# A change to a kernel

A Trainium2 kernel in raw Bass. Each change is traced through the code before it is run; then its result is given, and at the end why.

## The inputs

From the reference program:

~~~python
D_MODEL = 2048
BATCH = 1
SEQ = 128
DEPTH = 1
DEC_BATCH = 1
DEC_SEQ = 512
PAST_LEN = 128
GRID_W = 64
N_MOD = 6
EPS = 1e-6
DN_HEADS = 8
DN_DK = 128
DN_DV = 128
DN_CHUNK = 64
CONV_K = 3
QK_W = DN_HEADS * DN_DK
V_W = DN_HEADS * DN_DV
GM_GROUPS = 8
GM_CH = 128
GM_WIDTH = GM_GROUPS * GM_CH
GM_CHUNK = 128
N_IN = 2 * QK_W + 2 * V_W + 4 * DN_HEADS + 2 * GM_WIDTH + 2 * D_MODEL
PEER_HEADS = 8
PEER_NKEYS = 128
PEER_EXPERTS = PEER_NKEYS * PEER_NKEYS
PEER_DKEY = 256
PEER_TOPK = 16
PEER_TOKEN_BLOCK = 128
kernel_name = "hybrid_deltanet_gmlp_peer_diffusion_step"
_drawn_inputs = setup_inputs
def setup_inputs(seed: int = 0) -> dict:
    key = jax.random.key(seed)
    ks = jax.random.split(key, 32)
    f32 = jnp.float32
    L, D = DEPTH, D_MODEL
    nrm = lambda k, shape, scale: jax.random.normal(k, shape, f32) * scale
    dt = jnp.exp(jax.random.uniform(ks[11], (L, 2, DN_HEADS), f32, np.log(1e-3), np.log(1e-1)))
    return {
        'x_prompt': nrm(ks[0], (BATCH, SEQ, D), 1.0),
        'x_sample': nrm(ks[1], (DEC_BATCH, DEC_SEQ, D), 1.0),
        'state_delta': nrm(ks[2], (DEC_BATCH, DEPTH, 2, DN_HEADS, DN_DK, DN_DV), DN_DK ** -0.5),
        'c': nrm(ks[3], (DEC_BATCH, D), 1.0),
        'c_ctx': nrm(ks[4], (D,), 1.0),
        'w_mod': nrm(ks[5], (L, D, N_MOD * D), D ** -0.5),
        'b_mod': nrm(ks[6], (L, N_MOD * D), 0.02),
        'norm_mix': 1.0 + nrm(ks[7], (L, D), 0.02),
        'w_in': nrm(ks[8], (L, D, N_IN), D ** -0.5),
        'conv_w': nrm(ks[9], (L, CONV_K, 2 * QK_W + V_W), CONV_K ** -0.5),
        'dn_a_log': jnp.log(jax.random.uniform(ks[10], (L, 2, DN_HEADS), f32, 1.0, 16.0)),
        'dn_dt_bias': dt + jnp.log(-jnp.expm1(-dt)),
        'dn_norm': 1.0 + nrm(ks[12], (L, DN_DV), 0.02),
        'gm_norm': 1.0 + nrm(ks[13], (L, GM_WIDTH), 0.02),
        'gm_w_s': nrm(ks[14], (L, GM_GROUPS, GM_CHUNK, GM_CHUNK), GM_CHUNK ** -0.5),
        'gm_b_s': 1.0 + nrm(ks[15], (L, GM_GROUPS, GM_CHUNK), 0.02),
        'w_branch_a': nrm(ks[16], (L, V_W, D), V_W ** -0.5),
        'w_branch_b': nrm(ks[17], (L, GM_WIDTH, D), GM_WIDTH ** -0.5),
        'w_out': nrm(ks[18], (L, D, D), D ** -0.5),
        'norm_ffn': 1.0 + nrm(ks[19], (L, D), 0.02),
        'peer_w_query': nrm(ks[20], (L, D, PEER_HEADS, PEER_DKEY), D ** -0.5),
        'peer_sub_keys': nrm(ks[21], (L, PEER_HEADS, 2, PEER_NKEYS, PEER_DKEY // 2), (PEER_DKEY // 2) ** -0.5),
        'peer_u': nrm(ks[22], (L, PEER_EXPERTS, D), D ** -0.5),
        'peer_v': nrm(ks[23], (L, PEER_EXPERTS, D), PEER_HEADS ** -0.5),
        'norm_final': 1.0 + nrm(ks[24], (D,), 0.02),
    }
def setup_inputs(seed=0):
    import zlib
    import numpy as np
    out = dict(_drawn_inputs(seed))
    spreads = {}
    factors = {'dn_norm': 22.505,
     'gm_norm': 20.016,
     'gm_b_s': 22.832,
     'norm_ffn': 10.89,
     'norm_final': 8.146}
    for name, (base, spread) in spreads.items():
        noise = np.random.default_rng([zlib.crc32(name.encode()), seed]).standard_normal(out[name].shape)
        drawn = base * np.exp(spread * noise) if base else spread * noise
        out[name] = __import__('jax').numpy.asarray(drawn.astype(out[name].dtype))
    for name, factor in factors.items():
        out[name] = (out[name] * factor).astype(out[name].dtype)
    return out
~~~

## The kernel

This version passes the check below. Parts that the changes do not touch are left out, as marked.

~~~python
import math
from contextlib import ExitStack
import numpy as np
import concourse.bass as bass
from concourse import mybir
from concourse.alu_op_type import AluOpType as ALU
ACT = mybir.ActivationFunctionType
AX_X = mybir.AxisListType.X
F32 = mybir.dt.float32
I32 = mybir.dt.int32
U32 = mybir.dt.uint32
P = 128
D = 2048
KD = D // P
# ... lines 15 to 17 left out
H = 8
HD = H * P
# ... lines 20 to 25 left out
LEVELS = 7
# ... lines 27 to 36 left out
DENSE = 224
# ... lines 38 to 40 left out
TOKENS = 8
# ... lines 42 to 48 left out
        self.engine, self.sem, self.count = engine, sem, 0
# ... lines 50 to 57 left out
def after(e, sem, n):
    if n > 0:
        e.wait_ge(sem, n)
def wide(ap, n):
    return ap.unsqueeze(2).to_broadcast([P, ap.shape[1], n])
def over(ap, n):
    return ap.unsqueeze(1).to_broadcast([P, n, ap.shape[1]])
RING, E, HL, C, DD, BG, ARENA = 0, 8192, 12288, 20480, 32768, 41216, 50176
def allocate(nc, ctx):
# ... lines 67 to 84 left out
    t.log_decay = sb("log_decay", [NB, 2 * H])
    t.beg = sb("beg", [NB, 2 * H])
    t.g = sb("g", [NB, 2 * H])
    t.stat = sb("stat", [64])
    t.ps = ctx.enter_context(nc.psum_tensor("ps", [P, 8, COL], F32))
# ... lines 90 to 103 left out
    t.tile_done = t.sem("tile_done")
    t.tiles = 0
# ... lines 106 to 117 left out
    t.rows, t.issued, t.held = 0, 0, 0
# ... lines 119 to 122 left out
    for g, first, nb in ((c, 0, 1), (l, 1, 4), (p, 1, 1), (r, 2, 3)):
        g.cond, g.first, g.nb, g.nt, g.ctx = min(first, 1), first, nb, nb * P, first == 0
# ... lines 125 to 148 left out
    c.more, l.more = C + 3072, BG
# ... lines 150 to 187 left out
def tile_done(e, t, n):
    e.wait_ge(t.tile_done, t.tiles + n + 1)
# ... lines 190 to 257 left out
def mod_store(pool, t, n):
    pool.wait_ge(t.mod_row, n + 1)
    pool.dma_start(t.mod_rows[:, n * COL:(n + 1) * COL], t.mod_line).then_inc(t.mod_out[n % 2], 16)
def mod_feed(pool, t, a, m, store=True):
    if m + 3 < 4 * M_REST:
        mod_load(pool, t, a, m + 3)
    n = m // 4
    if m % 4 == 2:
        after(pool, t.mod_row, n - 1)
        pool.dma_start(t.mod_bias[n % 2], a["b_mod"][:, (n + M_FIRST) * COL:(n + M_FIRST + 1) * COL]
                       .partition_broadcast(2)).then_inc(t.mod_bias_in[n % 2], 16)
    if m % 4 == 3 and n and store:
        mod_store(pool, t, n - 1)
def take(t, counts, slots, base=0, extra=()):
    t.ids = [*range(base, base + slots), *extra]
    out, t.slots, t.held = [], len(t.ids), t.rows
    for n in counts:
        n = min(n, ROWS - t.rows)
        out.append(range(t.rows, t.rows + n))
        t.rows += n
    for e in range(max(t.held, t.issued), t.rows):
        place_row(t, e, t.ids[(e - t.held) % t.slots])
    return out
# ... lines 281 to 330 left out
def use_rows(dve, nc, t, rows):
    for e in rows:
        slot, full, landed = t.place[e]
        dve.wait_ge(full, landed)
        if turns(t, e):
            weigh(dve, nc, t, e)
        use_row(dve, nc, t, e, slot)
# ... lines 338 to 343 left out
def modulation(nc, t, a, block):
    groups = M_FIRST
    tiles = 4 * groups
# ... lines 347 to 372 left out
    def _(act):
# ... lines 374 to 411 left out
        nc.scalar.activation(t.gate_const[:, 0:16], t.gate_const[:, 0:16], ACT.Exp).then_inc(t.init, 1)
    @block.tensor
    def _(pe):
# ... lines 415 to 430 left out
        for n in range(groups):
            after(pe, copied, n - 1)
            for kq in range(4):
                tile_full(pe, t, 4 * n + kq)
                mm = modulate(pe, t.ps[:, n % 2, :], t, 4 * kq, tile_slot(t, 4 * n + kq), kq == 0, kq == 3)
                mm.then_inc(t.tile_done, 1)
# ... lines 437 to 442 left out
    def _(dve):
# ... lines 444 to 472 left out
        for i, out in ((0, t.shift1), (1, t.scale1)):
            nc.vector.tensor_tensor(out[:], t.ps[:, 2, 2 * KD * i:2 * KD * (i + 1)].rearrange("p (k c) -> p k c", c=2),
                                    wide(bias[:, KD * i:KD * (i + 1)], 2), ALU.add).then_inc(biased, 1)
# ... lines 476 to 479 left out
def mixer_input(nc, t, a, block):
# ... lines 481 to 484 left out
    first = (0, 4, 6, 2)
# ... lines 486 to 500 left out
    def _(pe):
        pe.wait_ge(t.normed_done, NB)
        for k in range(KD):
# ... lines 504 to 507 left out
            for b in range(NB):
                out = t.ps[:, first[k % 4], (b - 1) * P:b * P] if b else t.ps[:, first[k % 4] + 1, 0:P]
                mm = pe.transpose(out, x[b][:, k * P:(k + 1) * P], t.ident[:])
            mm.then_inc(turned, 1)
# ... lines 512 to 524 stand in the diff
    q, ks = g.heads[:, 0:8, 0:P], g.heads[:, 8:16, 0:P]
    gate = lambda ap, h, w=1: ap[:, g.first, h:h + w]
    d.first = 20
    def bank(i):
        return t.ps[:, i, :].rearrange("p (h n) -> p h n", h=4)
    def banks(i):
        return t.ps[:, i:i + 2, :].rearrange("p u (h n) -> p (u h) n", h=4)
    def half(ap, u):
        return ap[:, 4 * u:4 * u + 4]
    def on_tensor(pe, n):
        if n == 19:
            pe.wait_ge(t.heads_done, 2 * H)
            pe.wait_ge(t.norm_step, 4 * H)
            pe.wait_ge(t.gates, 10)
# ... lines 539 to 549 left out
        if n == 22:
# ... lines 551 to 553 left out
            mm.then_inc(s["mt_ps"], 1)
    def on_vector(dve, n):
        if n == 20:
            dve.wait_ge(t.masks_in, 16)
            dve.wait_ge(s["er_done"], 1)
# ... lines 559 to 565 left out
            nc.vector.tensor_tensor(tail, banks(4)[:, :, P - 1], gate(t.log_decay, 0, 8),
                                    ALU.subtract).then_inc(s["diff_done"], 1)
        if n == 21:
            dve.wait_ge(s["gram_ps"], 2)
            for u in range(2):
                dve.wait_ge(s["exp_done"], 2 * u + 1)
                for h in range(4 * u, 4 * u + 4):
                    ins = nc.vector.scalar_tensor_tensor(
                        out=m_[:, h], in0=bank(6 + h // 4)[:, h % 4], scalar=gate(t.beta, h), in1=m_[:, h],
                        op0=ALU.mult, op1=ALU.mult)
            ins.then_inc(made, 1)
            dve.wait_ge(made, 1)
            nc.vector.tensor_tensor(m_, m_, over(t.ident[:], H), ALU.add).then_inc(s["m_done"], 1)
# ... lines 579 to 584 stand in the diff
            dve.wait_ge(s["mt_copied"], 2)
            nc.vector.tensor_tensor(xt, mt, over(nmask[:, 1, 0], H), ALU.mult).then_inc(s["x_done"], 1)
    def on_scalar(act, n, used):
        if n == 19:
            act.wait_ge(t.rows_used, used)
            act.wait_ge(s["decay_ps"], 1)
            nc.scalar.activation(qd, banks(4), ACT.Exp).then_inc(s["er_done"], 1)
        if n == 20:
            for u in range(2):
                for i, (ap, scale) in enumerate(((m_, -1.0), (qk, 1.0))):
                    act.wait_ge(s["diff_done"], 2 * u + i + 1)
                    nc.scalar.activation(half(ap, u), half(ap, u), ACT.Exp, scale=scale).then_inc(s["exp_done"], 1)
            act.wait_ge(s["diff_done"], 5)
            nc.scalar.activation(tail, tail, ACT.Exp).then_inc(s["exp_done"], 1)
# ... lines 599 to 604 stand in the diff
def qkv(nc, t, a, g, block):
    nt, nb, ctx = g.nt, g.nb, g.ctx
# ... lines 607 to 612 left out
    blocks = slice(g.first, g.first + nb)
    beta, log_decay, beg, gl = (x[:, blocks, :] for x in (t.beta, t.log_decay, t.beg, t.g))
    consts_in, conv_step, psum_read, silu_done, sq_done, norm_ps, norm_step, qk_done, gates_ps, gates = (
        t.sem("qk_" + n) for n in ("consts_in", "conv_step", "psum_read", "silu_done", "sq_done", "norm_ps", "norm_step",
                                   "qk_done", "gates_ps", "gates"))
    masks_in = t.sem("qk_masks_in")
    t.heads_done, t.values_done, t.columns_read, t.gates, t.masks_in = qk_done, silu_done, psum_read, gates, masks_in
    tiles, normed = 3 * H, 2 * H
    head = None if ctx else first_batch(nc, t, g)
    t.head, t.norm_step = head, norm_step
# ... lines 623 to 629 stand in the diff
    @block.sync
    def _(sp):
# ... lines 632 to 634 left out
        for n in range(4, tiles):
            load_tile(sp, t, a["w_qkv"], n, n)
            if n == 16:
                sp.dma_start(g.d(4096, 2304), a["c_masks"]).then_inc(masks_in, 16)
    @block.gpsimd
# ... lines 640 to 646 stand in the diff
                    nc.gpsimd.tensor_tensor(heads[:, n - 1, :], s[(n - 1) % 2], norm, ALU.mult).then_inc(qk_done, 1)
                if n == 0:
                    pool.wait_ge(t.index_done, 2)
                gather_until(pool, nc, t, a, min(behind[n].stop + (6 if n < head.first - 1 else 2), t.rows))
    @block.tensor
    def _(pe):
# ... lines 653 to 669 left out
        def gate_rows():
            pe.wait_ge(gates, 1)
# ... lines 672 to 675 left out
        def cumsums():
            pe.wait_ge(gates, 7)
# ... lines 678 to 683 left out
        for n in range(tiles):
# ... lines 685 to 689 left out
            project(pe, t.ps[:, n % 4, 0:nt], tile_slot(t, n), h).then_inc(t.tile_done, 1)
# ... lines 691 to 707 left out
    def _(dve):
# ... lines 709 to 726 left out
        def last_product():
            dve.wait_ge(gates, 9)
            nc.vector.tensor_tensor(beg, beg, beta, ALU.mult).then_inc(gates, 1)
        for n in range(tiles):
# ... lines 731 to 741 left out
            if n == q + 2:
                dve.wait_ge(gates_ps, 2)
                nc.vector.tensor_tensor(beg, raw[:, :, 16:32], over(t.gate_const[:, 16:32], nb),
                                        ALU.add).then_inc(gates, 1)
            if n == q + 3:
                dve.wait_ge(gates, 5)
                nc.vector.scalar_tensor_tensor(out=log_decay, in0=beg, scalar=0.0, in1=log_decay, op0=ALU.max,
                                               op1=ALU.add).then_inc(gates, 1)
                dve.wait_ge(gates, 6)
                nc.vector.scalar_tensor_tensor(out=gl, in0=log_decay, scalar=-1.0,
                                               in1=over(t.gate_const[:, 0:16], nb),
                                               op0=ALU.mult, op1=ALU.mult).then_inc(gates, 1)
            if n == q + 7 and not ctx:
                last_product()
            if n == q + 5:
                dve.wait_ge(gates_ps, 3)
                nc.vector.tensor_copy(log_decay, t.ps[:, sums, 0:16 * nb].rearrange("p (b n) -> p b n", b=nb)
# ... lines 759 to 766 stand in the diff
            act.wait_ge(norm_ps, n + 1)
# ... lines 768 to 770 left out
            else:
                nc.scalar.activation(norm, t.ps[:, 4 + n % 2, 0:nt], ACT.Ln, bias=t.eps).then_inc(norm_step, 1)
                act.wait_ge(norm_step, 2 * n + 1)
                nc.scalar.activation(norm, norm, ACT.Exp, scale=-0.5,
                                     bias=t.q_log if n < H else 0.0).then_inc(norm_step, 1)
        for n in range(tiles):
            if ctx and n % 4 == 0 and n:
# ... lines 778 to 783 stand in the diff
                nc.scalar.activation(s[n % 2], y[n % 2], ACT.Silu).then_inc(silu_done, 1)
                act.wait_ge(silu_done, n + 1)
                after(act, norm_ps, n)
                nc.scalar.activation(sq, s[n % 2], ACT.Square).then_inc(sq_done, 1)
# ... lines 788 to 794 stand in the diff
                nc.scalar.activation(beg, log_decay, ACT.Exp).then_inc(gates, 1)
            if n == q + 1:
                act.wait_ge(gates_ps, 1)
                nc.scalar.activation(gate_part, t.ps[:, sums, 0:nt], ACT.Copy).then_inc(gates, 1)
            if n == q + 2:
                act.wait_ge(gates, 2)
                nc.scalar.activation(beta, raw[:, :, 0:16], ACT.Sigmoid)
                nc.scalar.activation(log_decay, beg, ACT.Abs).then_inc(gates, 1)
                act.wait_ge(gates, 3)
                nc.scalar.activation(log_decay, log_decay, ACT.Exp, scale=-1.0).then_inc(gates, 1)
                act.wait_ge(gates, 4)
# ... lines 806 to 814 stand in the diff
    r8 = t.m[:, RING:RING + 8192].rearrange("p (u h n) -> p u h n", u=8, h=H)
    pms, m_, mt, lev, rhs = [r8[:, 0], r8[:, 6]], *(r8[:, i] for i in (1, 2, slice(3, 5), 5))
    e8 = t.m[:, E:E + 4096].rearrange("p (u h n) -> p u h n", u=4, h=H)
    more = t.m[:, g.more:g.more + 5 * HD].rearrange("p (u h n) -> p u h n", u=5, h=H)
    kd, vn = e8[:, 0], e8[:, 1]
    head = None if ctx else t.head
    qd, qk = [e8[:, 2], e8[:, 3]], [more[:, 0], r8[:, 7]]
    x_, xt = [more[:, 1], more[:, 2]], [more[:, 3], more[:, 4]]
    nmask = g.d(4096, 1792).rearrange("p (r l n) -> p r l n", r=2, l=LEVELS)
# ... lines 824 to 826 left out
    tail = t.stat[:, 0:8]
    h_part = t.m[:, HL + D:HL + 4 * D]
    h_out, h_in = t.sem("dn_h_out"), t.sem("dn_h_in")
    loads = 0 if ctx else 2 * nb - 1
    behind = take(t, [4] * loads, 3, 6)
    def bank(i):
        return t.ps[:, i, :].rearrange("p (h n) -> p h n", h=4)
    def banks(i):
        return t.ps[:, i:i + 2, :].rearrange("p u (h n) -> p (u h) n", h=4)
    def half(ap, u):
        return ap[:, 4 * u:4 * u + 4]
# ... lines 838 to 844 left out
        return 12 * n + (0, 2, 4, 8, 10, 11, 12)[k]
# ... lines 846 to 857 stand in the diff
    def _(sp):
        if not ctx:
            sp.dma_start(t.h_rows, h_part).then_inc(h_out, 16)
        if ctx:
            sp.wait_ge(s["batch_done"], 1)
            sp.dma_start(a["new_state"][0].rearrange("h d e -> d h e"), st).then_inc(s["state_out"], 16)
# ... lines 864 to 870 stand in the diff
        if not ctx:
            sp.wait_ge(t.rows_used, behind[-1].stop)
            sp.dma_start(h_part, t.h_rows).then_inc(h_in, 16)
# ... lines 874 to 876 left out
        sp.wait_ge(s["vn_ps"], 4 * nb)
# ... lines 878 to 884 stand in the diff
            sp.wait_ge(s["state_out"], 32)
    @block.gpsimd
    def _(pool):
        def masked(n, r, k):
# ... lines 889 to 908 stand in the diff
            pool.wait_ge(s["seen_scaled"], n + 1)
# ... lines 910 to 933 stand in the diff
    def _(pe):
        def products(out, lhs, rhs):
            for h in range(H):
                mm = pe.matmul(bank(out + h // 4)[:, h % 4], lhs[:, h], rhs(h), start=True, stop=True)
            return mm
        def turned(out, ap):
            for h in range(H):
                mm = pe.transpose(bank(out + h // 4)[:, h % 4], ap[:, h], t.ident[:])
            return mm
        def half_products(out, u, lhs, rhs):
            for h in range(4 * u, 4 * u + 4):
                mm = pe.matmul(bank(out + u)[:, h % 4], lhs[:, h], rhs[:, h], start=True, stop=True)
            return mm
# ... lines 947 to 963 left out
        def decays(n, r, j, b):
            after(pe, s["vtok_read"] if ctx else s["seen_scaled"], n)
            for h in range(H):
                cum = t.log_decay[:, g.first + b, 8 * r + h:8 * r + h + 1]
                mm = pe.transpose(bank(h // 4)[:, h % 4], cum.to_broadcast([P, P]), t.ident[:])
            mm.then_inc(s["decay_ps"], 1)
        def corner_products(u, lhs, rhs, r):
            rows, cols = slice(64 * (1 - r), 64 * (1 - r) + 64), slice(64 * r, 64 * r + 64)
            for h in range(4 * u, 4 * u + 4):
                mm = pe.matmul(bank(4 + u)[rows, h % 4, cols], lhs[:, h, rows], rhs[:, h, cols], start=True, stop=True,
# ... lines 974 to 981 left out
        def seen_by_keys(n, r, j, b):
            ks = tokens(heads[:, 8:16], b)
            pe.wait_ge(s["state_in"], 16 * (r + 1))
            pe.wait_ge(s["vtok_read"], n + 1)
# ... lines 986 to 992 stand in the diff
            q, ks = tokens(heads[:, 0:8], b), tokens(heads[:, 8:16], b)
            pe.wait_ge(s["diff_done"], 5 * n + 5)
            products(0, ks, lambda h: q[:, h]).then_inc(s["kq_ps"], 1)
        def turn_m(n, r, j, b):
            pe.wait_ge(s["m_done"], n + 1)
# ... lines 998 to 1008 stand in the diff
                mm = half_products(4, u, lhs, x_[n % 2])
            else:
                mm = paired_products(4, u, lhs, x_[n % 2])
            mm.then_inc(s["p_ps"], 1)
        def outputs_out(n, u):
            if 0 < n <= nb:
                pe.wait_ge(s["o_copied"], 2 * (n - 1) + u + 1)
            elif n:
                pe.wait_ge(s["o_read"], 2 * (n - 1 - nb) + u + 1)
# ... lines 1018 to 1038 left out
        def levels(n, r, j, b):
# ... lines 1040 to 1045 left out
            for k in range(1, LEVELS):
                if k < LEVELS - 1:
                    left_products(n, r, k)
                right_products(n, r, k)
                if k < LEVELS - 1:
# ... lines 1051 to 1058 stand in the diff
                if n + 1 < 2 * nb:
                    if k == 3:
                        decays(n + 1, *order[n + 1])
                    if k in (4, 5):
                        gram(n + 1, *order[n + 1], halves=(k - 4,))
        def finish(n, r, j, b):
            if n + 1 < 2 * nb:
                scores_of(n + 1, *order[n + 1])
# ... lines 1067 to 1071 left out
            for u in range(2):
                half_products(2, u, xt[n % 2], vn if ctx else rhs).then_inc(s["vn_ps"], 1)
            if n + 1 < 2 * nb:
                turn_m(n + 1, *order[n + 1])
            if not ctx:
                pe.wait_ge(s["qd_done"], n + 1)
            for u in range(2):
                pe.wait_ge(s["vn_copied"], 2 * n + u + 1)
                for h in range(4 * u, 4 * u + 4):
                    if not ctx:
                        pe.matmul(bank(2 + u)[:, h % 4], qd[n % 2][:, h], st[:, h], start=True, stop=False)
# ... lines 1083 to 1097 stand in the diff
        for n, at in enumerate(order):
            levels(n, *at)
            finish(n, *at)
    @block.vector
    def _(dve):
        step = Chain(dve, s["x_step"])
        def gate(ap, r, b, u, w):
            return ap[:, g.first + b, 8 * r + u:8 * r + u + w]
        def differences(n, u, r, j, b):
            dve.wait_ge(s["decay_ps"] if ctx else s["er_done"], n + 1)
# ... lines 1108 to 1117 left out
        def strict(n, u, r, j, b):
            dve.wait_ge(s["gram_ps"], 2 * n + u + 1)
            dve.wait_ge(s["exp_done"], 5 * n + 2 * u + 1)
            for h in range(4 * u, 4 * u + 4):
                ins = nc.vector.scalar_tensor_tensor(
                    out=m_[:, h], in0=bank(6 + h // 4)[:, h % 4], scalar=gate(t.beta, r, b, h, 1),
                    in1=m_[:, h], op0=ALU.mult, op1=ALU.mult)
            step.sig(ins)
            if u:
                step.sync()
                nc.vector.tensor_tensor(m_, m_, over(t.ident[:], H), ALU.add).then_inc(s["m_done"], 1)
# ... lines 1129 to 1134 stand in the diff
        def second_factor(n, r, j, b):
            dve.wait_ge(s["mt_copied"], 2 * n + 2)
            nc.vector.tensor_tensor(xt[n % 2], mt, over(nmask[:, 1 - r, 0], H), ALU.mult).then_inc(s["x_done"], 1)
        def level(n, r, k):
# ... lines 1139 to 1144 left out
            after(dve, s["xt_done"], 6 * n + k - 1)
            side = slice(0, P) if k < LEVELS - 1 else slice(64 * r, 64 * r + 64)
# ... lines 1147 to 1153 stand in the diff
            for u in range(2):
                strict(0, u, *order[0])
            first_factor(0, *order[0])
            second_factor(0, *order[0])
        for n, at in enumerate(order):
            r, j, b = at
            rows = behind[n] if n < loads else range(0)
            for k in range(1, LEVELS):
                level(n, r, k)
                if k == 1:
# ... lines 1164 to 1172 stand in the diff
                    use_rows(dve, nc, t, rows[0:1])
                elif n + 1 < 2 * nb:
                    if k < 6:
                        differences(n + 1, k - 4, *order[n + 1])
                    if k > 4:
                        strict(n + 1, k - 5, *order[n + 1])
            if n + 1 < 2 * nb:
                first_factor(n + 1, *order[n + 1])
                use_rows(dve, nc, t, rows[1:2])
                second_factor(n + 1, *order[n + 1])
            if r:
                dve.wait_ge(s["o_copied"], 2 * nb)
                for u in range(2):
# ... lines 1186 to 1198 stand in the diff
        def root(n):
            act.wait_ge(s["decay_ps"], n + 1)
            nc.scalar.activation(qd[n % 2], banks(0), ACT.Exp).then_inc(s["er_done"], 1)
        def exponents(n, u):
            for i, (ap, scale) in enumerate(((m_, -1.0), (qk[n % 2], 1.0))):
                act.wait_ge(s["diff_done"], 5 * n + 2 * u + i + 1)
                nc.scalar.activation(half(ap, u), half(ap, u), ACT.Exp, scale=scale).then_inc(s["exp_done"], 1)
            if u:
                act.wait_ge(s["diff_done"], 5 * n + 5)
# ... lines 1208 to 1216 stand in the diff
                for u in range(2):
                    act.wait_ge(s["p_ps"], 12 * n + 2 * (k - 1) + u + 1)
                    nc.scalar.activation(half(pms[k % 2], u), bank(4 + u), ACT.Copy).then_inc(s["p_copied"], 1)
            elif k < LEVELS - 1:
                act.wait_ge(s["p_ps"], 12 * n + 2 * k)
                for q in range(2 ** (5 - k)):
                    c = mask_column(k, q, r)
                    nc.scalar.activation(groups(pms[k % 2], k, q, r), groups(banks(4), k, q, r), ACT.Copy,
# ... lines 1225 to 1245 left out
        for n, (r, j, b) in enumerate(order):
# ... lines 1247 to 1257 left out
            for u in range(2):
                act.wait_ge(s["vn_ps"], 2 * n + u + 1)
                nc.scalar.activation(half(vn, u), bank(2 + u), ACT.Copy).then_inc(s["vn_copied"], 1)
            if n + 1 < 2 * nb:
                transposed(n + 1)
            if r == 0:
                for u in range(2):
                    act.wait_ge(s["o_ps"], 2 * n + u + 1)
                    nc.scalar.activation(half(o_all[:, b], u), bank(2 + u), ACT.Copy).then_inc(s["o_copied"], 1)
def branches(nc, t, a, g, block):
    nt, nb, ctx, h, o = g.nt, g.nb, g.ctx, g.h, g.o_all
# ... lines 1269 to 1279 left out
    (gm_in, o_step, o_root, oT_ps, oT_read, z_read, o_staged, vg_bank, vg_done, vg_step, mix_ps, mix_read, u_read) = (
        t.sem("br_" + n) for n in ("gm_in", "o_step", "o_root", "oT_ps", "oT_read", "z_read", "o_staged", "vg_bank",
# ... lines 1282 to 1288 stand in the diff
        for n in range(4, H):
# ... lines 1290 to 1299 left out
        for n in range(4):
# ... lines 1301 to 1307 stand in the diff
        pool.wait_ge(o_step, 2 * nb + 2)
        for n in range(H):
# ... lines 1310 to 1312 left out
            if ctx:
                if n in (5, 7):
                    mod_feed(pool, t, a, m0 + n // 2 - 2)
# ... lines 1316 to 1324 left out
    def _(pe):
# ... lines 1326 to 1339 left out
        for n in range(H):
            after(pe, z_read, n - 3)
            if n == 0 and not ctx:
                pe.wait_ge(t.h_in, 16)
            tile_full(pe, t, n)
            project(pe, t.ps[:, n % 4, 0:nt], tile_slot(t, n), h).then_inc(t.tile_done, 1)
            turn(n)
        for c in range(2):
            for kq in range(4):
# ... lines 1349 to 1361 left out
                mm.then_inc(t.tile_done, 1)
        for n in range(H):
# ... lines 1364 to 1367 left out
            project(pe, t.ps[:, n % 4, 0:nt], tile_slot(t, H + 8 + n), h).then_inc(t.tile_done, 1)
# ... lines 1369 to 1371 left out
                mod_sum(pe, t, m0 // 4 + n // 2)
# ... lines 1373 to 1379 stand in the diff
            flat = o[:, b].rearrange("p h n -> p (h n)")
# ... lines 1381 to 1453 left out
def merge(nc, t, a, g, block):
    nt, nb, ctx, h, merged = g.nt, g.nb, g.ctx, g.h, g.merged
# ... lines 1456 to 1459 left out
    behind = take(t, [0] * KD if ctx else [2] * 5 + [1] * 9 + [0, 0] if nb == 1 else [10] * (KD - 3) + [8, 0, 0], 5)
# ... lines 1461 to 1486 left out
    def _(pe):
        if joined:
            pe.wait_ge(t.u_read, H)
        for n in range(KD):
            for s, (x, chunks) in enumerate(((h, KD), (on, H), (h, KD), (gm, H))):
# ... lines 1492 to 1497 left out
                project(pe, t.ps[:, 4 * (n % sets) + s, 0:nt], tile_slot(t, 4 * n + s), x,
                        chunks).then_inc(t.tile_done, 1)
# ... lines 1500 to 1507 left out
    def _(act):
# ... lines 1509 to 1512 left out
        if nb == 1:
            act.dma_start(g.x[:, 0], a["x"][0] if ctx else t.x_rows[g.first]).then_inc(ahead, 16)
# ... lines 1515 to 1549 left out
def merge_one(nc, t, a, g, block):
    ctx, h, merged = g.ctx, g.h, g.merged
    sig = [t.m[:, E + i * COL:E + (i + 1) * COL] for i in range(2)]
    row_part, other = t.m[:, E + 2 * COL:E + 3 * COL], t.m[:, E + 3 * COL:E + 4 * COL]
    behind = take(t, [0] * 16 if ctx else [2] * 5 + [1] * 9 + [0, 0], 5)
# ... lines 1555 to 1582 left out
    def _(pe):
# ... lines 1584 to 1591 left out
        for c in range(4):
            for s, (x, tiles) in enumerate(((h, 4), (g.on, 2), (h, 4), (g.gm, 2))):
# ... lines 1594 to 1596 left out
                for kq in range(tiles):
# ... lines 1598 to 1602 left out
                    mm.then_inc(t.tile_done, 1)
# ... lines 1604 to 1610 left out
    def _(act):
# ... lines 1612 to 1617 left out
        act.dma_start(g.x[:, 0], a["x"][0] if ctx else t.x_rows[g.first]).then_inc(ahead, 16)
# ... lines 1619 to 1659 left out
def output_projection(nc, t, a, g, block):
    nb, ctx, merged, x = g.nb, g.ctx, g.merged, g.x
# ... lines 1662 to 1667 left out
    behind = take(t, [12, 4, 4, 4, 4, 4, 3, 2, 0, 0, 0, 0, 0] if last else [0] * (4 * nb + 1), 4)
# ... lines 1669 to 1718 left out
    def _(act):
# ... lines 1720 to 1727 left out
        if last:
            for b in range(nb):
                act.dma_start(x[:, b], t.x_rows[g.first + b]).then_inc(x2_in, 16)
# ... lines 1731 to 1755 left out
    def _(pe):
        if last:
            pe.wait_ge(t.part_step, KD)
        def part_products(c, kq, b):
# ... lines 1760 to 1766 left out
            if b == nb - 1:
                mm.then_inc(t.tile_done, 1)
# ... lines 1769 to 1845 left out
def expert_input(nc, t, a, g, block):
    nb, x, h2t, rows_in, h2_done = g.nb, g.x, g.h2t, t.rows_in, t.h2_done
# ... lines 1848 to 1850 left out
    def _(act):
        t.root(act, nb - 1)
        for b in range(nb):
            act.dma_start(t.x_rows[g.first + b], x[:, b]).then_inc(t.x_spilled, 16)
# ... lines 1855 to 1875 left out
def scores(nc, t, a, g, block):
    nb, nt, ctx, h2t = g.nb, g.nt, g.ctx, g.h2t
# ... lines 1878 to 1908 left out
    tiles = 2 * H
    q_banks, s_first, s_banks = (2, 2, 4) if nb == 3 else (4, 4, 2 if ctx else 4)
    m0 = 6 * H
    behind = take(t, [12, 3, 3, 2, 3, 3, 3, 2, 0] if nb == 3 else [0 if ctx else 4] + [0] * H, 4 if nb == 3 else 3)
# ... lines 1913 to 1962 left out
    def _(pe):
# ... lines 1964 to 1974 left out
        for n in range(tiles):
            after(pe, query_done, n - q_banks + 1)
            tile_full(pe, t, n)
            project(pe, t.ps[:, n % q_banks, 0:nt], tile_slot(t, n), h2t).then_inc(t.tile_done, 1)
# ... lines 1979 to 1991 left out
    def soften(act):
        act.wait_ge(exp_done, 1)
        nc.scalar.activation(g.best, g.best, ACT.Exp).then_inc(exp_done, 1)
# ... lines 1995 to 2015 left out
    def _(dve):
# ... lines 2017 to 2038 left out
        def route(h):
# ... lines 2040 to 2070 left out
            first, second = spot_f[:, 0:n5], spot_f[:, n5:2 * n5]
# ... lines 2072 to 2109 left out
        dve.wait_ge(t.x_spilled, 16 * (NB - 1 + g.first + nb))
# ... lines 2111 to 2126 left out
        nc.vector.tensor_tensor(flat, flat, wide(total, TOPK), ALU.subtract).then_inc(exp_done, 1)
# ... lines 2128 to 2136 left out
def experts(nc, t, a, block):
# ... lines 2138 to 2157 left out
    kept = t.m[:, C + 8192:C + 8192 + KD * DENSE].rearrange("p (c n) -> p c n", n=DENSE)
# ... lines 2159 to 2169 left out
    slot_of, fill, before, last_in, fills = [], [], [], [None] * 4, [0] * 4
# ... lines 2171 to 2197 left out
    behind = take(t, counts, 4)
# ... lines 2199 to 2204 left out
    def _(sp):
        for n in range(4 * HALF):
            if n < 3:
                sp.wait_ge(t.tile_done, base - 3 + n)
# ... lines 2209 to 2224 left out
        for k, rows in enumerate(behind):
# ... lines 2226 to 2233 left out
    def _(pe):
# ... lines 2235 to 2244 left out
        def gates(h, g):
# ... lines 2246 to 2331 left out
    def _(act):
        def gelu(h, s):
            n = settled(h, s)
            bank = t.ps[:, u_banks[h][s % 2], 0:DENSE]
# ... lines 2336 to 2357 left out
        def keep(i):
            for c in range(8 * i, 8 * i + 8):
# ... lines 2360 to 2363 left out
                nc.scalar.activation(kept[:, c], t.ps[:, bank_of[0][c], 0:DENSE], ACT.Copy).then_inc(kept_done, 1)
        def fold(i):
            first, w = passes[1][i]
            act.wait_ge(keys_kept, 3)
            for c in range(first, first + w):
                if c < first + w - 1:
                    act.wait_ge(bank_done, 14 + c + 1 - i)
                else:
                    act.wait_ge(tile, 3 * HALF + 4 * (first + w))
# ... lines 2373 to 2404 left out
        def store(i):
# ... lines 2406 to 2472 left out
    def _(dve):
        def hot(h, g):
# ... lines 2475 to 2479 left out
            elif n == 0:
                dve.wait_ge(keys_kept, 3)
                dve.wait_ge(aux_in, 32)
                dve.wait_ge(t.tile_done, base)
# ... lines 2484 to 2490 left out
        def gate(h, s):
            g = group_at[h].get(s - 1)
            if g is not None:
                bank = t.ps[:, 2 + g % 2, :].rearrange("p (u i) -> p i u", u=TOKENS)
# ... lines 2495 to 2498 left out
                nc.vector.tensor_copy(cols[:, s:HALF], bank[:, s:HALF]).then_inc(gated, 1)
# ... lines 2500 to 2642 left out
        for first, n in PASSES[h]:
# ... lines 2644 to 2651 left out
def constants():
# ... lines 2653 to 2656 left out
    for level in range(LEVELS):
        b = 2 ** level
        half = (i // b) % 2
# ... lines 2660 to 2680 left out
    rows, cols = enc(tokens // 64).astype(np.float32), enc(tokens % 64).astype(np.float32)
# ... lines 2682 to 2731 left out
~~~

## The check

Each version is built for the chip and then run in the instruction-level simulator with its race detector on. The run must end, and the outputs must be finite and agree with the reference within bounds. A version can fail by a data race, a semaphore race, a deadlock, NaN or inf, wrong values, a read of memory that it has not written, or a refusal by the build. The simulator fills memory that was never written with NaN and refuses most reads of bytes that still belong to an earlier tile.

## Change 1, to the kernel above

~~~diff
--- before.py
+++ after.py
@@ -512,13 +512,13 @@
 def first_batch(nc, t, g):
     d = Store()
     names = ("decay_ps", "gram_ps", "kq_ps", "mt_ps", "er_done", "diff_done", "exp_done", "m_done", "tok_done", "x_done",
-             "mt_copied")
+             "mt_copied", "first_masked")
     d.s = s = {n: t.sem("dn_" + n) for n in names}
     made = t.sem("dn_strict_made")
     e8 = t.m[:, E:E + 4096].rearrange("p (u h n) -> p u h n", u=4, h=H)
     more = t.m[:, g.more:g.more + 5 * HD].rearrange("p (u h n) -> p u h n", u=5, h=H)
     m_, mt, qk, qd, x_, xt = e8[:, 1], more[:, 2], more[:, 0], e8[:, 2], more[:, 1], more[:, 3]
-    d.mt = mt
+    d.mt, d.first_level = mt, more[:, 4]
     nmask = g.d(4096, 1792).rearrange("p (r l n) -> p r l n", r=2, l=LEVELS)
     above, below = g.d(5888, P), g.d(6144, P)
     tail = t.stat[:, 0:8]
@@ -579,6 +579,12 @@
             dve.wait_ge(s["m_done"], 1)
             nc.vector.tensor_tensor(x_, m_, over(nmask[:, 0, 0], H), ALU.mult)
         if n == 22:
+            dve.wait_ge(s["mt_ps"], 1)
+            for u in (1, 0):
+                if not u:
+                    dve.wait_ge(s["mt_copied"], 1)
+                nc.vector.tensor_tensor(half(d.first_level, u), bank(6 + u), over(nmask[:, 1, 1], 4),
+                                        ALU.mult).then_inc(s["first_masked"], 1)
             dve.wait_ge(s["exp_done"], 5)
             dve.wait_ge(s["kq_ps"], 1)
             nc.vector.tensor_tensor(qk, banks(4), qk, ALU.mult).then_inc(s["tok_done"], 1)
@@ -599,6 +605,8 @@
         if n == 22:
             act.wait_ge(s["mt_ps"], 1)
             for u in range(2):
+                if u:
+                    act.wait_ge(s["first_masked"], 1)
                 nc.scalar.activation(half(mt, u), bank(6 + u), ACT.Copy).then_inc(s["mt_copied"], 1)
     d.on_tensor, d.on_vector, d.on_scalar = on_tensor, on_vector, on_scalar
     return d
@@ -623,7 +631,7 @@
     if ctx:
         behind = take(t, [0] * tiles, 6)
     else:
-        behind = take(t, [2] + [5, 4] * 3 + [5, 5, 4] * 4 + [5], 6) + take(t, [3, 3, 2, 0], 0, extra=(2, 3))
+        behind = take(t, [2] + [5, 4] * 3 + [5, 5, 4] * 4 + [5], 6) + take(t, [3, 2, 1, 0], 0, extra=(2, 3))
         head_rows = behind[head.first - 1].stop
     q, sums, raws = (18, 5, 4) if ctx else (4, 6, 7)
     raw = t.ps[:, raws, 0:32 * nb].rearrange("p (b n) -> p b n", b=nb)
@@ -640,7 +648,9 @@
     def _(pool):
         for n in range(tiles):
             if ctx:
-                mod_feed(pool, t, a, n)
+                if n % 4 == 3 and n > 4:
+                    mod_store(pool, t, n // 4 - 1)
+                mod_feed(pool, t, a, n, store=False)
             else:
                 if 1 <= n <= normed:
                     pool.wait_ge(norm_step, 2 * n)
@@ -759,8 +769,6 @@
                                       ).then_inc(gates, 1)
         if ctx:
             mod_finish(dve, nc, t, tiles // 4 - 1)
-        if ctx:
-            last_product()
     @block.scalar
     def _(act):
         def root(n):
@@ -778,6 +786,8 @@
                 mod_copy(act, nc, t, n // 4 - 1)
             if 1 <= n <= normed:
                 root(n - 1)
+            if head and n == 22:
+                head.on_scalar(act, n, head_rows)
             act.wait_ge(psum_read, n + 1)
             if n < normed:
                 after(act, qk_done, n - 1)
@@ -788,7 +798,7 @@
             else:
                 nc.scalar.activation(heads[:, n, :], y[n % 2], ACT.Silu).then_inc(silu_done, 1)
             gelu_rows(act, nc, t, behind[n])
-            if head:
+            if head and n != 22:
                 head.on_scalar(act, n, head_rows)
             if n == q + 6 and not ctx:
                 act.wait_ge(gates, 8)
@@ -806,9 +816,6 @@
                 nc.scalar.activation(log_decay, log_decay, ACT.Ln, bias=1.0).then_inc(gates, 1)
         if ctx:
             mod_copy(act, nc, t, tiles // 4 - 1)
-        if ctx:
-            act.wait_ge(gates, 8)
-            nc.scalar.activation(beg, log_decay, ACT.Exp).then_inc(gates, 1)
     t.tiles += tiles
 def deltanet(nc, t, a, g, block):
     nb, ctx, heads, o_all = g.nb, g.ctx, g.heads, g.o_all
@@ -846,12 +853,16 @@
     s = {n: head.s[n] if head and n in head.s else t.sem("dn_" + n) for n in (
         "decay_ps", "gram_ps", "kq_ps", "ktok_ps", "vtok_ps", "mt_ps", "p_ps", "left_ps", "right_ps", "seen_ps", "vn_ps",
         "o_ps", "s_ps",
-        "state_scaled", "qd_done", "level_masked", "rhs_done",
+        "state_scaled", "qd_done", "first_masked", "level_masked", "rhs_done",
         "diff_done", "m_done", "tok_done", "vtok_read", "ktok_read", "x_done", "xt_done", "x_step", "o_read", "batch_done",
         "er_done", "exp_done", "mt_copied", "p_copied", "p_cleared", "seen_scaled", "vn_copied", "o_copied",
         "state_out", "state_in")}
-    t.h_in, t.batch_done = h_in, s["batch_done"]
+    t.h_in, t.outputs_read = h_in, s["o_read"]
     order = [(r, j, j if r == 0 else nb - 1 - j) for r in range(2) for j in range(nb)]
+    def keeps(n):
+        return ctx or (n + 1) % nb > 0
+    def kept(n):
+        return n if ctx else n - n // nb
     def tokens(ap, b):
         return ap[:, :, b * P:(b + 1) * P]
     @block.sync
@@ -864,7 +875,7 @@
         for r in range(2):
             if not ctx:
                 if r:
-                    sp.wait_ge(s["batch_done"], nb * r)
+                    sp.wait_ge(s["o_ps"], 2 * nb)
                 else:
                     sp.wait_ge(t.rows_used, behind[0].start)
                 sp.dma_start(st, a["state"][r].rearrange("h d e -> d h e")).then_inc(s["state_in"], 16)
@@ -878,7 +889,7 @@
         load_tile(sp, t, a["w_z"], 2, 2)
         sp.wait_ge(s["o_ps"], 4 * nb)
         load_tile(sp, t, a["w_z"], 3, 3)
-        sp.wait_ge(s["s_ps"], 4 * nb)
+        sp.wait_ge(s["s_ps"], 2 * kept(2 * nb))
         if ctx:
             sp.wait_ge(s["batch_done"], 2)
             sp.dma_start(a["new_state"][1].rearrange("h d e -> d h e"), st).then_inc(s["state_out"], 16)
@@ -889,20 +900,20 @@
             after(pool, s["p_ps"], 12 * (n - 1) + 2 * k)
             nc.gpsimd.tensor_tensor(lev[:, k % 2], mt if n or ctx else head.mt, over(nmask[:, 1 - r, k], H),
                                     ALU.mult).then_inc(s["level_masked"], 1)
-        def first_levels(n, r, j, b):
+        def second_level(n, r, j, b):
             pool.wait_ge(s["mt_copied"], 2 * n + 2)
-            masked(n, r, 1)
             masked(n, r, 2)
         def scale_state(n, r, j, b):
             last = P - 1 if r == 0 else 0
-            after(pool, s["batch_done"], n)
+            after(pool, s["batch_done"], kept(n))
             if j == 0:
                 pool.wait_ge(s["state_in"], 16 * (r + 1))
             pool.wait_ge(s["er_done"], n + 1)
             nc.gpsimd.tensor_tensor(st2, st, qd[n % 2][:, :, last:last + 1].to_broadcast([P, H, P]),
                                     ALU.mult).then_inc(s["state_scaled"], 1)
         def scale_queries(n, r, j, b):
-            pool.wait_ge(s["state_scaled"], n + 1)
+            pool.wait_ge(s["er_done"], n + 1)
+            after(pool, s["state_scaled"], kept(n + 1))
             nc.gpsimd.tensor_tensor(qd[n % 2], qd[n % 2], tokens(heads[:, 0:8], b), ALU.mult).then_inc(s["qd_done"], 1)
         def join_rhs(n):
             pool.wait_ge(s["vtok_read"], n + 1)
@@ -910,24 +921,25 @@
             nc.gpsimd.tensor_tensor(rhs, vn, rhs, ALU.subtract).then_inc(s["rhs_done"], 1)
         pool.wait_ge(t.masks_in, 16)
         if head:
+            pool.wait_ge(t.tile_done, t.tiles - 1)
+        second_level(0, *order[0])
+        if head:
             pool.wait_ge(t.tile_done, t.tiles)
-        first_levels(0, *order[0])
         if loads:
             pool.wait_ge(h_out, 16)
             gather_until(pool, nc, t, a, behind[0].start + 2)
         for n, at in enumerate(order):
-            if not ctx:
+            if not ctx and keeps(n):
                 scale_state(n, *at)
             if n < loads:
                 gather_until(pool, nc, t, a, behind[n].start + 3)
-            if not ctx:
-                join_rhs(n)
             if n < loads:
                 gather_until(pool, nc, t, a, behind[n].start + 4)
             if not ctx:
+                join_rhs(n)
                 scale_queries(n, *at)
             if n + 1 < 2 * nb:
-                first_levels(n + 1, *order[n + 1])
+                second_level(n + 1, *order[n + 1])
             if n + 1 < loads:
                 gather_until(pool, nc, t, a, behind[n + 1].start + 2)
     @block.tensor
@@ -986,7 +998,7 @@
             products(0, ks, lambda h: st[:, h]).then_inc(s["seen_ps"], 1)
         def gram(n, r, j, b, halves=(0, 1)):
             ks = tokens(heads[:, 8:16], b)
-            after(pe, s["ktok_read"], n)
+            after(pe, s["ktok_read"], kept(n))
             for u in halves:
                 half_products(6, u, ks, ks).then_inc(s["gram_ps"], 1)
         def scores_of(n, r, j, b):
@@ -998,11 +1010,12 @@
             turned(6, m_).then_inc(s["mt_ps"], 1)
         def sub_products(n, r, k, u):
             if k < 3:
-                pe.wait_ge(s["level_masked"], 2 * n + k)
+                pe.wait_ge(s["first_masked"] if k == 1 else s["level_masked"], 2 * n + 2 if k == 1 else n + 1)
             pe.wait_ge(s["x_done"], 6 * n + k) if k > 1 else pe.wait_ge(s["tok_done"], n + 1)
             if k > 1:
                 pe.wait_ge(s["p_copied"], copies(n, k - 1))
-            lhs = lev[:, k % 2] if k < 3 else mt if n or ctx else head.mt
+            first = lev[:, 1] if n or ctx else head.first_level
+            lhs = first if k == 1 else lev[:, 0] if k == 2 else mt if n or ctx else head.mt
             if k == LEVELS - 1:
                 mm = corner_products(u, lhs, x_[n % 2], r)
             elif k == 1:
@@ -1051,8 +1064,9 @@
                     for u in range(2):
                         sub_products(n, r, k + 1, u)
                 if k == 1:
-                    after(pe, s["batch_done"], n)
+                    after(pe, s["batch_done"], kept(n))
                     pe.wait_ge(s["mt_copied"], 2 * n + 2)
+                if k == 1 and keeps(n):
                     turned(6, tokens(heads[:, 8:16], b)).then_inc(s["ktok_ps"], 1)
                 if k == 2 and not ctx:
                     seen_by_keys(n, r, j, b)
@@ -1083,15 +1097,17 @@
                     mm = pe.matmul(bank(2 + u)[:, h % 4], qk[n % 2][:, h], vn[:, h], start=ctx, stop=True)
                 mm.then_inc(s["o_ps"], 1)
                 if n + 1 < 2 * nb:
+                    pe.wait_ge(s["first_masked"], 2 * n + 4 - u)
                     pe.wait_ge(s["mt_copied"], 2 * n + 3 + u)
-                half_products(6, u, kd, vn).then_inc(s["s_ps"], 1)
+                if keeps(n):
+                    half_products(6, u, kd, vn).then_inc(s["s_ps"], 1)
         if ctx:
             pe.wait_ge(t.heads_done, 2 * H)
             pe.wait_ge(t.columns_read, 3 * H)
-            pe.wait_ge(t.gates, 10)
+            pe.wait_ge(t.gates, 8)
+            decays(0, *order[0])
             pe.wait_ge(t.mod_copied, 6)
             pe.wait_ge(t.mod_row, 6)
-            decays(0, *order[0])
             gram(0, *order[0])
             scores_of(0, *order[0])
             turn_m(0, *order[0])
@@ -1129,6 +1145,12 @@
         def first_factor(n, r, j, b):
             dve.wait_ge(s["m_done"], n + 1)
             nc.vector.tensor_tensor(x_[n % 2], m_, over(nmask[:, r, 0], H), ALU.mult)
+            dve.wait_ge(s["mt_ps"], n + 1)
+            for u in (1, 0):
+                if not u:
+                    dve.wait_ge(s["mt_copied"], 2 * n + 1)
+                nc.vector.tensor_tensor(half(lev[:, 1], u), bank(6 + u), over(nmask[:, 1 - r, 1], 4),
+                                        ALU.mult).then_inc(s["first_masked"], 1)
             dve.wait_ge(s["exp_done"], 5 * n + 5)
             dve.wait_ge(s["kq_ps"], n + 1)
             nc.vector.tensor_tensor(qk[n % 2], banks(0), qk[n % 2], ALU.mult).then_inc(s["tok_done"], 1)
@@ -1147,7 +1169,7 @@
             cols = changed(xt[n % 2], k, 1 - r)[side]
             nc.vector.tensor_tensor(cols, cols, compact(3, k)[side], ALU.add).then_inc(s["xt_done"], 1)
         if ctx:
-            dve.wait_ge(t.gates, 10)
+            dve.wait_ge(t.gates, 8)
             dve.wait_ge(t.masks_in, 16)
             for u in range(2):
                 differences(0, u, *order[0])
@@ -1164,9 +1186,12 @@
                     dve.wait_ge(s["vtok_ps"], n + 1)
                     nc.vector.tensor_tensor(vn, banks(0), wide(gate(t.beta, r, b, 0, 8), P),
                                             ALU.mult).then_inc(s["vtok_read"], 1)
+                    if 0 < n <= loads:
+                        use_rows(dve, nc, t, behind[n - 1][2:3])
                 elif k == 2:
-                    dve.wait_ge(s["ktok_ps"], n + 1)
-                    nc.vector.tensor_tensor(kd, banks(6), wide(tail, P), ALU.mult).then_inc(s["ktok_read"], 1)
+                    if keeps(n):
+                        dve.wait_ge(s["ktok_ps"], kept(n) + 1)
+                        nc.vector.tensor_tensor(kd, banks(6), wide(tail, P), ALU.mult).then_inc(s["ktok_read"], 1)
                     if 0 < n <= loads:
                         use_rows(dve, nc, t, behind[n - 1][3:])
                 elif k == 3:
@@ -1186,13 +1211,14 @@
                     out = half(o_all[:, b], u)
                     dve.wait_ge(s["o_ps"], 2 * n + u + 1)
                     nc.vector.tensor_tensor(out, out, bank(2 + u), ALU.add).then_inc(s["o_read"], 1)
-            use_rows(dve, nc, t, rows[2:3])
-            dve.wait_ge(s["s_ps"], 2 * n + 2)
+            if not keeps(n):
+                continue
+            dve.wait_ge(s["s_ps"], 2 * kept(n) + 2)
             if ctx:
                 after(dve, s["state_out"], 16 * r)
                 nc.vector.tensor_copy(st, banks(6)).then_inc(s["batch_done"], 1)
             else:
-                dve.wait_ge(s["state_scaled"], n + 1)
+                dve.wait_ge(s["state_scaled"], kept(n) + 1)
                 nc.vector.tensor_tensor(st, st2, banks(6), ALU.add).then_inc(s["batch_done"], 1)
     @block.scalar
     def _(act):
@@ -1208,9 +1234,11 @@
                 nc.scalar.activation(tail, tail, ACT.Exp).then_inc(s["exp_done"], 1)
         def transposed(n):
             act.wait_ge(s["mt_ps"], n + 1)
-            after(act, s["level_masked"], 2 * n)
+            after(act, s["level_masked"], n)
             after(act, s["p_ps"], 12 * n)
             for u in range(2):
+                if u:
+                    act.wait_ge(s["first_masked"], 2 * n + 1)
                 nc.scalar.activation(half(mt, u), bank(6 + u), ACT.Copy).then_inc(s["mt_copied"], 1)
         def copy_products(n, r, k):
             if k < 3:
@@ -1282,7 +1310,7 @@
                                    "vg_done", "vg_step", "mix_ps", "mix_read", "u_read"))
     t.u_read, t.mix_read = u_read, mix_read
     m0 = 3 * H
-    behind = take(t, [0] * (2 * H + 1) if ctx else [5, 4] * (H // 2) + [34] + [5] * (H - 2) + [4, 0], 4)
+    behind = take(t, [0] * (2 * H + 1) if ctx else [5, 4] * (H // 2) + [36] + [5] * (H - 2) + [4, 0], 4)
     z_behind, vg_behind, u_behind = behind[0:H], behind[H], behind[H + 1:]
     @block.sync
     def _(sp):
@@ -1301,7 +1329,7 @@
             load_tile(sp, t, a["w_ga_r"], 2 * H + 8 + n, n)
     @block.gpsimd
     def _(pool):
-        pool.wait_ge(t.batch_done, 2 * nb)
+        pool.wait_ge(t.outputs_read, 2 * nb)
         nc.gpsimd.memset(bs_rows, 0.0).then_inc(bs_zero, 1)
         if not ctx:
             gather_rows(pool, nc, t, a, [range(t.held, t.held)], 0)
@@ -1373,7 +1401,7 @@
         mix(H - 1)
     @block.vector
     def _(dve):
-        dve.wait_ge(t.batch_done, 2 * nb)
+        dve.wait_ge(t.outputs_read, 2 * nb)
         for b in range(nb):
             if b:
                 dve.wait_ge(o_step, 2 * b)
~~~

### Trace

**Step 1. Hunks in order.**
- `first_batch`: new semaphore `first_masked`, new buffer `d.first_level = more[:, 4]`. DVE now masks level 1 straight from PSUM banks 7 and 6, and ACT interleaves its copies.
- `qkv`: row counts `[3,3,2,0]` become `[3,2,1,0]`; `mod_store` goes ahead of the load; the ctx `beg` exp and product are gone; `on_scalar(22)` moves earlier.
- `deltanet`: `keeps`/`kept` skip the last state update of each direction when not ctx. Pool makes level 2 only, DVE makes level 1 in `lev[:, 1]`. `join_rhs` moves, row `[2:3]` moves to the next trip's k==1, `decays(0)` moves ahead of the mod waits.
- `branches`: `[34]` becomes `[36]`; two `batch_done` waits become `outputs_read` (`o_read`).

**Step 2. Head masking at n=22.** DVE waits `mt_ps` 1, reads bank 7 and increments `first_masked` to 1. It then waits `mt_copied` 1, reads bank 6 and increments to 2. ACT copies bank 6 (`mt_copied` 1), waits `first_masked` 1, and copies bank 7. Do the two share a bank at once? The skill's PSUM page calls any two-engine overlap on a bank and quadrant an error. Here DVE holds 7 while ACT holds 6, then they swap under waits. Each DVE operation has one PSUM input and fp32 data. The shapes are [P,4,128] on every operand.

**Step 3. Where is `more[:, 4]`?** For `l` it is BG+4096 = 45312 to 46336. `place_row`'s addresses are left out. If rows 2048 wide start at BG, that is slot 2, which the second `take` keeps live through `extra=(2, 3)`. New counts 3,2,1 give slots 2,3,2 | 3,2 | 3, so slot 2's last row belongs to n=21 and row six (n=22) uses slot 3. The old counts 3,3,2 put the seventh row in slot 2 at n=22. The reduction fits exactly, and DVE does both the use and the write, with its own `conv_step` waits of n=22 between them. In deltanet the same bytes are `xt[1]`, first written by `second_factor(1)` after DVE has consumed the level products of n=0. No overlap appears.

**Step 4. Can `on_scalar(22)` lock?** ACT now waits `mt_ps` and `first_masked` before `psum_read` 23. DVE's n=22 convolution needs at most the Silu of 21, already issued. A cycle is possible only if DVE's `use_rows` at n=22 precedes `on_vector` and waits for the gelu of that same row. Those lines are left out, and behind[22] is a single row. Nothing printed shows a cycle.

**Step 5. Pool mod order.** For n=7, 11, ..., 23, `mod_store(n//4-1)` now precedes the load; the stores are those of before. At n=7 it waits `mod_row` 1, which needs mod tiles 0..3, while tiles through 9 are already requested. At n=23 it waits `mod_row` 5, needing tiles through 19. Progress holds.

**Step 6. Gates for ctx.** The highest remaining increment is number 8, the copy of `log_decay` at q+5 = 23, inside the loop. The removed waits are 8 and 9 with increments 9 and 10; PE and DVE now wait 8. After number 8, ctx has no visible reader of `beg`. Early `decays(0)` writes banks 0 and 1, covered by `columns_read` 24. The writers of banks 6 and 7 (`gram`, `turn_m`) still follow the mod waits.

**Step 7. Counts of `kept`, nb=4.** keeps(n) is false for n=3 and 7. kept(0..8) = 0,1,2,3,3,4,5,6,6. `scale_state(4)` waits `batch_done` 3 and `state_in` 32; DVE adds st2 after `state_scaled` kept+1. The reload of `st` waits `o_ps` 8, the last output matmul of n=3. `seen_by_keys(3)` precedes it on PE, and the last write of `st` (`batch_done` 3) was waited for at k==1. The reload is ordered.

**Step 8. Banks 6 and 7 through n=3.** PE waits `first_masked` 8 in `sub_products`, then `batch_done` 3 and `mt_copied` 8. `ktok` is skipped. `gram(4)` waits `ktok_read` 3, which exists. For n=2, `gram(3)` also waits 3, n=2's own read. State products of n into bank 6 wait `first_masked` 2n+4 and `mt_copied` 2n+3; bank 7 needs 2n+3 and 2n+4. This matches the (1, 0) mask order. The final SP wait is 12 = 2·kept(8).

**Step 9. DVE now waits `mt_ps` in `first_factor(n+1)`.** PE reaches `turn_m(n+1)` after the `vn_ps` products, which need `rhs`. Pool's `join_rhs(n)` now stands behind gathering row start+3, whose slot is freed by row start+0, used at k==3 of n, before `first_factor`. `turn_m` waits only `m_done` in the printed part. ACT's `transposed(n+1)` follows its `vn` copies. There is no cycle.

**Step 10. Row `[2:3]` in the next trip.** Pool's `gather_until(behind[n+1].start + 2)` needs that row used at k==1 of n+1. Before it, Pool has issued `second_level(n+1)`, all PE needs from it there. `scale_state(n+1)` comes later and feeds only `state_scaled`. The last, n=7, uses `behind[6]`. The row total is -2 then +2, so later numbering holds.

**Step 11. `lev` buffers.** `lev[:, 0]` is RING 3072..4096, in slot 1; `tile_done` of t.tiles-1 covers tile 21 if slots are modulo 4. For n≥1, `after(p_ps, 12(n-1)+4)` frees it. `lev[:, 1]` is rewritten by DVE after the level products of n. `level_masked` now counts one per trip, and its two waits use n+1 and n.

**Step 12. Queries on skipped trips.** `scale_queries(3)` waits `er_done` 4 and `state_scaled` kept(4)=3, so it cannot run before the exp has written `qd`. At n=0 it waits 1. Both orders hold.

**Step 13. Branches waiting `o_read` 2·nb.** `o_read` rises only for r=1, to 2·nb. For `l`, the last trip has no state products, so nothing on PE trails it. For ctx, the last `half_products(6, 1, kd, vn)` and DVE's copy into `st` may still run when Pool does `memset(bs_rows)`. Does `bs_rows` overlap `kd` or `vn`? Its address is left out. Were it on `st`, the output DMA started after `batch_done` would already have been exposed. DVE itself issues its work in `branches` behind its wait for `s_ps` 4, which covers PE's last state products. This stays the open risk.

**Step 14. Weighing.** Every printed count and bank handover closes. The riskiest new access is DVE's read of bank 6+u beside ACT's, closed by `mt_copied` 2n+1 and `first_masked` 2n+1. What remains are unseen placements: `bs_rows` in ctx (a race) and `use_rows` at n=22 (a hang). The forecast is a pass.

Verdict before the run: it passes the check (chance of passing: 75 in 100).

### Result

The version passed the check. It also gave the right result on a Trainium2 chip.

## Why change 1 passed

A near version failed with a data race:

~~~text
PsumBankConflict: PSUM bank conflict (core 0): Activation READ(ps) and the earlier DVE READ(ps) both use PSUM bank 6, partitions 0-31, and nothing orders them: the earlier instruction is DVE instruction #190 and engine Activation is only synchronized with DVE instructions through #188.
Prior Instruction I-2717 : DVE TensorTensor wait:S[dn_mt_ps]>=1 out=[dt.float32@arena_sb_set+4096:[[50176, 128], [1, 1024]]] in=[dt.float32@ps_set+3072:[[4096, 128], [1, 1024]], dt.float32@arena_sb_set+37888:[[50176, 128], [0, 8], [1, 128]]] op=AluOpType.mult  update:S[dn_first_masked]++1
[cut]
~~~

From that version to this one (the hunks that bear on the fault; 3 others are left out):

~~~diff
--- before.py
+++ after.py
@@ -581,5 +581,9 @@
         if n == 22:
             dve.wait_ge(s["mt_ps"], 1)
-            nc.vector.tensor_tensor(d.first_level, banks(6), over(nmask[:, 1, 1], H), ALU.mult).then_inc(s["first_masked"], 1)
+            for u in (1, 0):
+                if not u:
+                    dve.wait_ge(s["mt_copied"], 1)
+                nc.vector.tensor_tensor(half(d.first_level, u), bank(6 + u), over(nmask[:, 1, 1], 4),
+                                        ALU.mult).then_inc(s["first_masked"], 1)
             dve.wait_ge(s["exp_done"], 5)
             dve.wait_ge(s["kq_ps"], 1)
@@ -602,4 +606,6 @@
             act.wait_ge(s["mt_ps"], 1)
             for u in range(2):
+                if u:
+                    act.wait_ge(s["first_masked"], 1)
                 nc.scalar.activation(half(mt, u), bank(6 + u), ACT.Copy).then_inc(s["mt_copied"], 1)
     d.on_tensor, d.on_vector, d.on_scalar = on_tensor, on_vector, on_scalar
@@ -1005,5 +1011,5 @@
         def sub_products(n, r, k, u):
             if k < 3:
-                pe.wait_ge(s["first_masked"] if k == 1 else s["level_masked"], n + 1)
+                pe.wait_ge(s["first_masked"] if k == 1 else s["level_masked"], 2 * n + 2 if k == 1 else n + 1)
             pe.wait_ge(s["x_done"], 6 * n + k) if k > 1 else pe.wait_ge(s["tok_done"], n + 1)
             if k > 1:
@@ -1092,5 +1098,5 @@
                 mm.then_inc(s["o_ps"], 1)
                 if n + 1 < 2 * nb:
-                    pe.wait_ge(s["first_masked"], n + 2)
+                    pe.wait_ge(s["first_masked"], 2 * n + 4 - u)
                     pe.wait_ge(s["mt_copied"], 2 * n + 3 + u)
                 if keeps(n):
@@ -1141,5 +1147,9 @@
             nc.vector.tensor_tensor(x_[n % 2], m_, over(nmask[:, r, 0], H), ALU.mult)
             dve.wait_ge(s["mt_ps"], n + 1)
-            nc.vector.tensor_tensor(lev[:, 1], banks(6), over(nmask[:, 1 - r, 1], H), ALU.mult).then_inc(s["first_masked"], 1)
+            for u in (1, 0):
+                if not u:
+                    dve.wait_ge(s["mt_copied"], 2 * n + 1)
+                nc.vector.tensor_tensor(half(lev[:, 1], u), bank(6 + u), over(nmask[:, 1 - r, 1], 4),
+                                        ALU.mult).then_inc(s["first_masked"], 1)
             dve.wait_ge(s["exp_done"], 5 * n + 5)
             dve.wait_ge(s["kq_ps"], n + 1)
@@ -1228,4 +1238,6 @@
             after(act, s["p_ps"], 12 * n)
             for u in range(2):
+                if u:
+                    act.wait_ge(s["first_masked"], 2 * n + 1)
                 nc.scalar.activation(half(mt, u), bank(6 + u), ACT.Copy).then_inc(s["mt_copied"], 1)
         def copy_products(n, r, k):
~~~

The rule comes from the message and the PSUM skill page: two engines may not use one bank and quadrant together, reads against reads included. The new level-1 mask makes DVE read banks 6 and 7 just as ACT copies them into `mt`.

The near version let both start on `mt_ps` alone, with DVE reading `banks(6)` in one instruction. Its message shows I-2717 waiting `S[dn_mt_ps]>=1`, reading 1024 columns from `ps_set+3072` (bank 6 onward). It writes `arena_sb_set+4096`, which is `lev[:, 1]`, so this is `first_factor` with n=0 in the ctx group. ACT's read of bank 6, likely the copy in `transposed(0)`, is ordered only through DVE #188, while the mask is #190.

In this version DVE takes bank 7 first while ACT takes bank 6. `dve.wait_ge(s["mt_copied"], 2 * n + 1)` holds DVE off bank 6 until ACT's first copy is complete. `act.wait_ge(s["first_masked"], 2 * n + 1)` holds ACT off bank 7. The head path does the same with counts of 1. PE waits for 2n+2 before using both halves. Before its state products it waits for 2n+4 and 2n+3 on banks 6 and 7, matching the (1, 0) order.

The trace in hindsight. The forecast was right. Step 2 decided it, with steps 8 and 14: for the reported race, the swap of banks 6 and 7 is what the near version lacked. Recounted and correct: `kept` 0,1,2,3,3,4,5,6,6 for nb=4; eight `gates` increments for ctx; final `s_ps` wait 12; rows 2,3,2 | 3,2 | 3; PE's waits 2n+4 and 2n+3.

Steps 3, 4, 6, 11 and 13 rested partly on left-out lines: row placement, `use_rows` at n=22, the mod banks and other readers of `beg`, the tile slots, and the address of `bs_rows`. The check's pass settles these for the checker: no hang at n=22 and no race reported on `bs_rows`. The chip run shows a right result only; it does not prove ordering there.

To carry over. When a second engine begins reading a PSUM bank that another engine already copies out, check for a completion wait between the two reads in each bank, and recount every consumer's wait if the read is split into halves.
